# A change to a kernel

A Trainium2 kernel in raw Bass. Each change is traced through the code before it is run; then its result is given, and at the end why.

## The inputs

From the reference program:

~~~python
D_MODEL = 1024
BATCH = 1
SEQ = 256
DEPTH = 2
N_HEADS = 16
HEAD_DIM = D_MODEL // N_HEADS
CONV_WIDTH = 31
D_FF = ((8 * D_MODEL // 3) + 127) // 128 * 128
N_EXPERTS = 8
TOP_K = 2
Q_BLOCK = 128
EPS = 1e-6
N_A_LAYERS = (DEPTH + 1) // 2
N_B_LAYERS = DEPTH - N_A_LAYERS
N_DENSE = (DEPTH + 1) // 2
N_MOE = DEPTH // 2
FORGET_BIAS_MEAN = 2.0
DEPTH_2 = 1
HEAD_DIM_2 = 64
MIX_WIDTH = D_MODEL
ATT_HEADS = 8
GDN_HEADS = 8
ATT_WIDTH = ATT_HEADS * HEAD_DIM_2
GDN_WIDTH = GDN_HEADS * HEAD_DIM_2
MOBA_BLOCK = 256
MOBA_TOPK = 3
MOBA_QCHUNK = 32
GDN_CHUNK = 64
CONV_WIDTH_2 = 4
D_FF_2 = 4 * D_MODEL
REL_BUCKETS = 32
REL_MAX_EXACT = 16
REL_MAX_DIST = 128
IN_SIZES = [ATT_WIDTH, ATT_WIDTH, ATT_WIDTH, 3 * GDN_WIDTH, GDN_WIDTH, GDN_HEADS, GDN_HEADS]
IN_COLS = sum(IN_SIZES)
_drawn_inputs = setup_inputs
def setup_inputs(seed=0):
    out = dict(first_inputs(seed))
    for name, value in second_inputs(seed + 1).items():
        if name != "x":
            out[name + "_2"] = value
    return out
def setup_inputs(seed=0):
    import zlib
    import numpy as np
    out = dict(_drawn_inputs(seed))
    spreads = {}
    factors = {}
    for name, (base, spread) in spreads.items():
        noise = np.random.default_rng([zlib.crc32(name.encode()), seed]).standard_normal(out[name].shape)
        drawn = base * np.exp(spread * noise) if base else spread * noise
        out[name] = __import__('jax').numpy.asarray(drawn.astype(out[name].dtype))
    for name, factor in factors.items():
        out[name] = (out[name] * factor).astype(out[name].dtype)
    return out
~~~

## The kernel

This version passes the check below. Parts that the changes do not touch are left out, as marked.

~~~python
from contextlib import ExitStack
import numpy as np
import concourse.bass as bass
from concourse import mybir
F32 = mybir.dt.float32
I32 = mybir.dt.int32
F32R = mybir.dt.float32r
ALU = mybir.AluOpType
ACT = mybir.ActivationFunctionType
AX = mybir.AxisListType.X
P = 128
D = 1024
SEQ = 256
TT = SEQ // P
DC = D // P
# ... lines 16 to 18 left out
DH = 64
# ... lines 20 to 22 left out
EXPERTS = 8
ATT2 = 512
GH = 8
# ... lines 26 to 31 left out
CONV_DVE = 6
SLOTS = 6
# ... lines 34 to 39 stand in the diff
SPLIT = 3
HALF = UNIT // 2
HALVES = 33
PAIRED = 30
# ... lines 44 to 47 left out
CONST = {n: i * P for i, n in enumerate(CONST_NAMES)}
LEVEL0 = len(CONST_NAMES) * P
IOTA8 = LEVEL0 + LEVELS * P
EPSCOL = IOTA8 + EXPERTS
HK = 384
# ... lines 53 to 59 stand in the diff
    N_VEC += _n
WF, WR, WAB = 0, DC * HEADS, DC * (HEADS + EXPERTS)
# ... lines 62 to 105 left out
def build(nc, dr, out, dbg=None):
    with ExitStack() as ctx:
        def sb(name, cols, dt=F32):
            return ctx.enter_context(nc.sbuf_tensor(name, [P, cols], dt))
        sems = {}
        def S(name):
            if name not in sems:
                sems[name] = ctx.enter_context(nc.semaphore(name))
            return sems[name]
        def sb2(name, cols):
            with nc.sbuf_tensor(name, [P, cols], F32) as plain:
                pass
            return plain, sb(name + "_r", cols, F32R)
        with nc.sbuf_tensor("ring", [P, SLOTS * UNIT], F32) as ring:
            pass
        raw = sb("raw", RAW * UNIT)
# ... lines 122 to 133 stand in the diff
        vec = sb("vec", N_VEC)
        nar = sb("nar", N_NARROW)
        row = sb("row", N_ROW)
        ss = sb("ss", 16)
        mid = sb("mid", 512)
        rt = sb("rt", 512)
        nit = sb("nit", 8, I32)
        ps = [ctx.enter_context(nc.psum_tensor(f"ps{b}", [P, 512], F32)) for b in range(8)]
        X = x_t[:, :].rearrange("p (t d) -> p t d", t=TT)
        H = h_t[:, :].rearrange("p (t d) -> p t d", t=TT)
        HT = ht_t[:, :].rearrange("p (c s) -> p c s", c=DC)
        F3c = f3[:, :].rearrange("p (c s) -> p c s", c=DC)
        def C(name, n=P):
            return cst[:, CONST[name]:CONST[name] + n]
        def V(name, i):
            return vec[:, VEC[name] + i:VEC[name] + i + 1]
        def slot(k):
            return ring[:, k * UNIT:(k + 1) * UNIT]
        pre = Banks([S(f"full{b}") for b in range(8)], [S(f"free{b}") for b in range(8)])
# ... lines 153 to 200 left out
        for tt in range(TT):
# ... lines 202 to 205 left out
        for tt in range(TT):
# ... lines 207 to 210 left out
        for tt in range(TT):
            for j in range(3):
                post.add(("tm", tt, j))
        for tt in range(TT):
# ... lines 215 to 217 left out
        for tt in range(TT):
# ... lines 219 to 222 left out
        for tt in range(TT):
# ... lines 224 to 233 left out
        for tt in range(TT):
# ... lines 235 to 240 left out
        for tt in range(TT):
# ... lines 242 to 247 left out
        for tt in range(TT):
# ... lines 249 to 261 left out
        def filled(eng, B, name):
            b, k = B.at[name]
            eng.wait_ge(B.full[b], k + 1)
            return ps[b]
# ... lines 266 to 284 left out
        U = big[:, 0:DC * UPAD].rearrange("p (c s) -> p c s", c=DC)
        CV = big[:, DC * UPAD:DC * UPAD + DC * SEQ].rearrange("p (c s) -> p c s", c=DC)
        SQ = f1[:, :].rearrange("p (c s) -> p c s", c=DC)
        CVB = f3[:, :].rearrange("p (c s) -> p c s", c=DC)
# ... lines 289 to 291 left out
        DIAG = ([f1[:, t * P:(t + 1) * P] for t in range(16)] + [h_t[:, t * P:(t + 1) * P] for t in range(16)]
                + [big[:, 8192 - (t + 1) * P:8192 - t * P] for t in range(30)])
        assert DC * (UPAD + SEQ) + 30 * P <= 8192 and len(DIAG) == (DC - CONV_DVE) * TAPS
        QZ = big[:, 0:HEADS * SEQ].rearrange("p (h s) -> p h s", s=SEQ)
        PR = big[:, 4096:4096 + 768].rearrange("p (b n) -> p b n", b=2)
        PT = big[:, 4864:4864 + 768].rearrange("p (b n) -> p b n", b=2)
        NL = big[:, 5632:5632 + SEQ]
        FA = big[:, 5888:5888 + 4 * SEQ].rearrange("p (b s) -> p b s", b=4)
        KT = f1[:, :].rearrange("p (c s) -> p c s", s=SEQ)
# ... lines 301 to 315 stand in the diff
        GATI = rt[:, 24:48].rearrange("p (t i) -> p t i", t=TT)
        UP2 = SEQ + TAPS2 - 1
        GU_ = big[:, 0:12 * UP2].rearrange("p (c s) -> p c s", c=12)
        GF = big[:, 3200:3200 + 12 * SEQ].rearrange("p (c s) -> p c s", c=12)
        TM = big[:, 0:3072].rearrange("p (t j n) -> p t j n", t=TT, j=3)
        KB = h_t[:, 0:1024].rearrange("p (t n) -> p t n", t=TT)
        QD = h_t[:, 1024:2048].rearrange("p (t n) -> p t n", t=TT)
# ... lines 323 to 329 left out
        MT = [big[:, 0:1024], SPARE[:, 0:1024]]
# ... lines 331 to 361 left out
        def _(sp):
            sp.dma_start(X, dr["x"].rearrange("(t p) d -> p t d", p=P)).then_inc(S("ld_x"), 16)
            sp.dma_start(cst[:, :], dr["const"]).then_inc(S("ld_const"), 16)
            sp.dma_start(vec[:, :], dr["vec"]).then_inc(S("ld_vec"), 16)
            sp.dma_start(nar[:, :], dr["narrow"]).then_inc(S("ld_narrow"), 16)
            sp.dma_start(row[:, :], dr["rows"].partition_broadcast(P)).then_inc(S("ld_row"), 16)
            sp.dma_start(gb[:, 0:D], dr["gains"][0, :].partition_broadcast(P)).then_inc(S("ld_gb0"), 16)
            sp.dma_start(gb[:, D:2 * D], dr["gains"][1, :].partition_broadcast(P)).then_inc(S("ld_gb1"), 16)
# ... lines 370 to 375 stand in the diff
                cols = UNIT // 2 if n == N_WIN + N_WOUT + N_GU + N_DOWN - 1 else UNIT
                sp.dma_start(slot(k)[:, 0:cols], ws[n, :, 0:cols]).then_inc(S(f"ld_w{k}"), 16)
            def expert_units(i, e):
                for j in range(LOADS):
                    k = j % RAW
                    gone = 2 * (j - RAW) + 2 + RAW if j >= RAW else j + 1
                    sp.wait_ge(S("split"), i * HALVES + gone)
                    h = 2 * j if j < PAIRED // 2 else j + PAIRED // 2
                    at, cols = h % 2 * HALF, UNIT if h < PAIRED else HALF
                    sp.dma_start(raw[:, k * UNIT:k * UNIT + cols],
                                 ws[bass.ds(e * PER_EXPERT + (N_PRE + h // 2), 1), :, at:at + cols].rearrange("a p n -> (a p) n"),
                                 ).then_inc(S(f"ld_e{k}"), 16)
            with sp.Fori(0, EXPERTS) as i:
                expert_units(i, i)
            sp.wait_ge(S("routed"), 1)
            n_items = sp.value_load(nit[0:1, 0:1], min_val=EXPERTS, max_val=EXPERTS + 3)
            with sp.If(n_items > EXPERTS):
# ... lines 393 to 399 stand in the diff
                if n == 0:
                    sp.wait_ge(S("split"), n_items * HALVES + RAW)
                if n == RAW:
                    sp.wait_ge(S("e_used"), n_items * HALVES + SPLIT)
                if n >= POST_SLOTS:
                    sp.wait_ge(S("used_b"), n - POST_SLOTS + 1)
                sp.dma_start(slot(k), ws[POST0 + n, :, :]).then_inc(S(f"ld_b{k}"), 16)
                if n == POST_SLOTS:
                    sp.wait_ge(S("gb1_used"), 1)
                    sp.dma_start(gb[:, D:2 * D], dr["gains"][3, :].partition_broadcast(P)).then_inc(S("ld_gb1"), 16)
            for tt in range(TT):
                sp.wait_ge(S("y_ready"), tt + 1)
                sp.dma_start(out[tt * P:(tt + 1) * P, :], X[:, tt, :]).then_inc(S("stored"), 16)
            sp.wait_ge(S("stored"), 16 * TT)
        @block.gpsimd
        def _(pool):
            nc.gpsimd.memset(U[:, :, 0:TAPS - 1], 0.0).then_inc(S("pad"), 1)
            pool.wait_ge(S("ld_gb0"), 16)
            pool.wait_ge(S("h_ready"), 2)
            for tt in range(TT):
                nc.gpsimd.tensor_tensor(X[:, tt, :], X[:, tt, :], gb[:, 0:D], ALU.add).then_inc(S("gb0_used"), 1)
# ... lines 421 to 428 stand in the diff
            pool.wait_ge(S("hk_ready"), 1)
            pool.dma_start(dr["scratch"], f1[0:GH, 0:HK]).then_inc(S("hk_out"), 16)
            pool.wait_ge(S("hk_out"), 16)
            for h in range(GH):
                src = bass.AP(dr["scratch"].tensor, h * HK, [[1, P], [1, SEQ]])
                pool.dma_start(HKB[:, h, :], src).then_inc(S("hk_in"), 16)
            pool.wait_ge(S("att_done"), 2)
            nc.gpsimd.memset(GU_[:, :, 0:TAPS2 - 1], 0.0).then_inc(S("pad"), 1)
        def norm_act(act, B, u, ready, order, gains):
            for s, v in ready:
                act.wait_ge(s, v)
            if dbg and f"x{u}" in dbg:
                act.dma_start(dbg[f"x{u}"].rearrange("(t p) d -> p t d", p=P), X).then_inc(S("dbg"), 16)
                dbg["n"] = dbg.get("n", 0) + 16
                act.wait_ge(S("dbg"), dbg["n"])
            for tt in range(TT):
                ins = nc.scalar.activation(H[:, tt, :], X[:, tt, :], ACT.Square, accum_out=ss[:, tt:tt + 1])
                ins.then_inc(S("sumsq"), 1)
            act.wait_ge(S("meansq"), order + 1)
            nc.scalar.activation(ss[:, 4:6], ss[:, 2:4], ACT.Sqrt).then_inc(S("root"), 1)
            if gains:
                transposed(act, B, u, gains, 0)
        def transposed(eng, B, u, gains, half):
            for j in range(half, 4, 2):
                bank = filled(eng, B, ("T", u, j))
                for g, (gname, dst) in enumerate(gains):
# ... lines 455 to 463 stand in the diff
        ht_count = {0: 0, 1: 1, 2: 2, 3: 4, 5: 5, 7: 6}
        def norm_dve(dve, ch, B, u, order, gains, normed=True):
            dve.wait_ge(S("sumsq"), 2 * (order + 1))
            nc.vector.tensor_scalar(ss[:, 2:4], ss[:, 0:2], 1.0 / D, EPS, ALU.mult, ALU.add).then_inc(S("meansq"), 1)
# ... lines 468 to 475 stand in the diff
        def pay(ins):
            if owed:
                ins.then_inc(S(owed.pop()), 1)
            return ins
        def norm_pe(pe, B, u, times):
            pe.wait_ge(S("h_ready"), 2 * times)
            for j in range(4):
                bank = opened(pe, B, ("T", u, j))
                for c in range(2 * j, 2 * j + 2):
                    for tt in range(TT):
                        o = (c % 2) * SEQ + tt * P
                        ins = nc.tensor.transpose(bank[:, o:o + P], H[:, tt, c * P:(c + 1) * P], C("ident"))
                        if tt == 0:
                            pay(ins)
                closed(B, ("T", u, j), ins)
# ... lines 491 to 493 left out
        def add_four(dve, B, name, done, final):
            for tt in range(TT):
                for c in range(2):
                    bank = filled(dve, B, (name, tt, c))
                    dst = X[:, tt, c * 512:(c + 1) * 512]
# ... lines 499 to 502 left out
        def queries_act(act, B, name, n):
            bank = filled(act, B, name)
            nc.scalar.activation(QZ[0:DH, 2 * n, :], bank[0:DH, 0:SEQ], ACT.Copy, scale=DH ** -0.5).then_inc(S("q_ready"), 1)
            ins = nc.scalar.activation(QZ[DH:P, 2 * n + 1, :], bank[DH:P, 0:SEQ], ACT.Copy, scale=DH ** -0.5)
            let_go(B, name, ins)
        def attention_act(act, B, a, heads, base):
            for h in range(heads + 2):
# ... lines 510 to 524 left out
                if 1 <= h <= heads:
                    bank = filled(act, B, ("PT", a, h - 1))
                    ins = nc.scalar.activation(PT[:, (h - 1) % 2, :], bank[:, 0:384], ACT.Copy)
# ... lines 528 to 534 left out
        def high_part(act, i, h):
# ... lines 536 to 539 left out
            nc.scalar.activation(half_of(wh, h % SPLIT), raw_half(h), ACT.Copy).then_inc(S("high"), 1)
        def low_part(dve, i, h):
# ... lines 542 to 567 stand in the diff
                nc.scalar.activation(ht_t[:, tt * D:(tt + 1) * D], M2[:, tt, :], ACT.Square,
                                     accum_out=ss[:, tt:tt + 1]).then_inc(S("sumsq"), 1)
            act.wait_ge(S("meansq"), order + 1)
            nc.scalar.activation(ss[:, 4:6], ss[:, 2:4], ACT.Sqrt).then_inc(S("root"), 1)
        def delta_act(act, ch):
# ... lines 573 to 579 stand in the diff
                bank = filled(act, post, ("z", tt))
                ins = nc.scalar.activation(ZS[:, tt, :], bank[:, :], ACT.Silu)
# ... lines 582 to 586 left out
            ch(nc.scalar.activation(BETA, TMP[1], ACT.Exp, scale=-1.0))
            ch(nc.scalar.activation(TMP[2], TMP[0], ACT.Abs))
            ch(nc.scalar.activation(TMP[2], TMP[2], ACT.Exp, scale=-1.0))
# ... lines 590 to 637 left out
        def _(act):
# ... lines 639 to 643 left out
            for i in range(DC):
# ... lines 645 to 649 left out
                if i == 0:
                    act.wait_ge(pre.full[pre.at[("T", 0, 3)][0]], 1)
                for n in range(i * per, min((i + 1) * per, len(DIAG))):
                    w = VEC["w_dw"] + n % TAPS * DC + CONV_DVE + n // TAPS
                    nc.scalar.activation(DIAG[n], C("ident"), ACT.Copy, scale=vec[:, w:w + 1]).then_inc(S("diag"), 1)
# ... lines 655 to 669 left out
            for i in range(DC):
                act.wait_ge(S("ln_y"), i + 1)
                nc.scalar.activation(HT[:, i, :], CV[:, i, :], ACT.Silu, scale=V("ln_g", i),
                                     bias=V("ln_b", i)).then_inc(S("silu_y"), 1)
# ... lines 674 to 680 left out
            norm_act(act, pre, 2, [(S("x_ffn"), 1)], 2, [("mix1", HT), ("kv", F3c)])
            act.wait_ge(S("pad"), 2)
# ... lines 683 to 685 left out
            ins = nc.scalar.activation(FA[0:HEADS, 0, :], bank[0:HEADS, 0:SEQ], ACT.Identity,
                                       bias=V("b_f", 0)[0:HEADS, :])
            s, k = let_go(pre, ("f",), ins)
            act.wait_ge(s, k)
            ch(nc.scalar.activation(FA[0:HEADS, 1, :], FA[0:HEADS, 0, :], ACT.Abs))
# ... lines 691 to 702 stand in the diff
                    w = 512 if s < 5 else 256
                    act.wait_ge(S("e_gu"), i * 12 + (2 * s + 1))
                    nc.scalar.activation(SG[:, s % 2, 0:w], ps[s % 2][:, 0:w], ACT.Silu).then_inc(S("e_silu"), 1)
                def tile_t(s):
                    w = 512 if s < 5 else 256
                    act.wait_ge(S("e_tr"), i * 6 + (s + 1))
                    nc.scalar.activation(ATEH[:, s % 2, 0:w], ps[6][:, 0:w], ACT.Copy).then_inc(S("e_ath"), 1)
                def high(*halves):
                    for h in halves:
                        high_part(act, i, h)
                nc.scalar.activation(mid[0:1, 508:509], cst[0:1, 0:1], ACT.Silu).then_inc(S("e_table"), 1)
                high(0, 1)
# ... lines 715 to 736 stand in the diff
                tile_t(3)
                high(27, 28, 29, 30)
# ... lines 739 to 750 stand in the diff
            delta_act(act, ch)
            mix_act(act, 6)
            norm_act(act, post, 7, [(S("x_mix"), 1)], 7, [("pre_mlp", HT)])
# ... lines 754 to 785 left out
        def route(dve, ch):
# ... lines 787 to 811 left out
            nc.vector.tensor_tensor(t2(5), t2(1), t2(0), ALU.subtract).then_inc(S("gap"), 1)
# ... lines 813 to 849 left out
        def select(dve, dst, i, ahead, done, gate_of):
            if gate_of is None:
                cols = POSI[:, :, 0]
            else:
# ... lines 854 to 859 left out
                cols = CP[:, base:base + 2]
            for tt in range(TT):
                nc.vector.tensor_scalar(dst[:, tt, :], C("iota"), cols[:, tt:tt + 1], None,
                                        ALU.is_equal).then_inc(S(done), 1)
        def mix_dve(dve, ch, name, order, gbn, done):
# ... lines 865 to 871 left out
            dve.wait_ge(S("sumsq"), 2 * (order + 1))
# ... lines 873 to 879 stand in the diff
                ch(nc.vector.tensor_tensor(X[:, tt, :], X[:, tt, :], M2[:, tt, :], ALU.add))
# ... lines 881 to 886 left out
        def per_head(a, tt=None):
            if tt is None:
                return a.unsqueeze(3).to_broadcast([P, TT, GH, DH])
            return a[:, tt, :].unsqueeze(2).to_broadcast([P, GH, DH])
        def delta_dve(dve, ch):
            for n in range(12):
                b, k = post.at[("g", n)]
                dve.wait_ge(post.free[b], k + 1)
                for t in range(TAPS2):
                    w = vec[:, VEC["conv2"] + t * 12 + n:VEC["conv2"] + t * 12 + n + 1]
                    src = GU_[:, n, t:t + SEQ]
# ... lines 898 to 962 left out
            for tt in range(TT):
                for q in range(2):
                    for n in ("KBT", "QDT"):
                        bank = filled(dve, post, (n, tt, q))
                        src = bank[0:DH, :].rearrange("p (h s) -> p h s", s=P)
# ... lines 968 to 995 left out
            for tt in range(TT):
                masked(tt, 0)
                nc.vector.tensor_tensor(by_head(WI[tt]), idb, by_head(CI[tt]), ALU.subtract).then_inc(S(f"wi_first{tt}"), 1)
# ... lines 999 to 1062 left out
        def _(dve):
# ... lines 1064 to 1068 left out
            dve.wait_ge(S("pad"), 1)
# ... lines 1070 to 1073 left out
                ins = nc.vector.scalar_tensor_tensor(U[:, i, TAPS - 1:UPAD], bank[:, 0:SEQ], V("b_in", i),
                                                     SIG[:, i % 2, :], ALU.add, ALU.mult)
# ... lines 1076 to 1078 left out
            def taps(i):
                for t in range(TAPS):
                    acc = (CV, CVB)[t % 2][:, i, :]
                    src, w = U[:, i, t:t + SEQ], vec[:, VEC["w_dw"] + t * DC + i:VEC["w_dw"] + t * DC + i + 1]
# ... lines 1083 to 1113 left out
            dve.wait_ge(S("gb0_used"), 2)
# ... lines 1115 to 1125 left out
            norm_dve(dve, ch, pre, 2, 2, [("mix1", HT), ("kv", F3c)])
            for n in range(DC):
                keys_dve(dve, pre, ("k", n), n)
            for tt in range(TT):
                for c in range(2):
                    bank = filled(dve, pre, ("v", tt, c))
                    ins = nc.vector.tensor_copy(f2[:, tt * D + c * 512:tt * D + (c + 1) * 512], bank[:, :])
# ... lines 1133 to 1137 left out
            ch(nc.vector.scalar_tensor_tensor(FA[0:HEADS, 1, :], FA[0:HEADS, 0, :], 0.0, FA[0:HEADS, 2, :],
                                              ALU.min, ALU.subtract))
            nc.vector.tensor_tensor_scan(NL[0:HEADS, :], FA[0:HEADS, 3, :], FA[0:HEADS, 1, :], 0.0, ALU.mult,
# ... lines 1141 to 1156 stand in the diff
                    w = 512 if s < 5 else 256
                    dve.wait_ge(S("e_gu"), i * 12 + (2 * s + 2))
                    dve.wait_ge(S("e_silu"), i * 6 + (s + 1))
                    nc.vector.tensor_tensor(PRD[:, s % 2, 0:w], ps[2 + s % 2][:, 0:w], SG[:, s % 2, 0:w],
# ... lines 1161 to 1164 left out
                def tile_low(s):
                    w = 512 if s < 5 else 256
                    dve.wait_ge(S("e_ath"), i * 6 + (s + 1))
# ... lines 1168 to 1173 stand in the diff
                low(5, 6)
                product(0)
# ... lines 1176 to 1194 left out
                product(4)
                low(29, 30)
# ... lines 1197 to 1206 stand in the diff
                dst = X[:, tt, c * 512:(c + 1) * 512]
                nc.vector.tensor_tensor(dst, dst, ps[4 + r][:, :], ALU.add).then_inc(S("last_added"), 1)
            dve.wait_ge(S("last_added"), 4)
            dve.sem_inc(S("experts_done"), 1)
            norm_dve(dve, ch, post, 4, 4, None, normed=False)
            dve.wait_ge(S("ld_gb1"), 16)
            for tt in range(TT):
                ch(nc.vector.scalar_tensor_tensor(X[:, tt, :], X[:, tt, :], ss[:, 6 + tt:7 + tt], gb[:, D:2 * D],
# ... lines 1215 to 1240 left out
        def _(pe):
# ... lines 1242 to 1343 left out
            pe.wait_ge(S("pad"), 1)
# ... lines 1345 to 1404 left out
            for tt in range(TT):
                for c in range(DC):
                    ins = nc.tensor.matmul(bank[:, tt * EXPERTS:(tt + 1) * EXPERTS], HT[:, c, tt * P:(tt + 1) * P], wr[:, c, :],
# ... lines 1408 to 1413 left out
            nc.tensor.matmul(bank[:, 0:e8], C("before"), RT[:, 0, :], start=True, stop=True)
            nc.tensor.matmul(bank[:, e8:2 * e8], C("ones"), RT[:, 0, :], start=True, stop=False)
            nc.tensor.matmul(bank[:, e8:2 * e8], C("before"), RT[:, 1, :], start=False, stop=True)
            nc.tensor.matmul(bank[:, 2 * e8:3 * e8], C("ones"), RT[:, 0, :], start=True, stop=False)
            ins = nc.tensor.matmul(bank[:, 2 * e8:3 * e8], C("ones"), RT[:, 1, :], start=False, stop=True)
# ... lines 1419 to 1438 stand in the diff
            pe.wait_ge(S("routed"), 1)
            n_items = pe.value_load(nit[0:1, 0:1], min_val=EXPERTS, max_val=EXPERTS + 3)
            with pe.Fori(0, n_items) as i:
# ... lines 1442 to 1451 left out
                def product(bank, n):
                    per = HALF // n
                    for part in range(DC // per):
                        h, l = (t.rearrange("p (c n) -> p c n", c=per) for t in half_unit())
                        for c in range(per):
                            k = part * per + c
                            first, ins = three(bank[:, 0:n], HTGH[:, k, :], HTGL[:, k, :], h[:, c, :], l[:, c, :],
# ... lines 1459 to 1461 left out
                        if part < DC // per - 1:
                            ins.then_inc(S("e_used"), 1)
                    ins.then_inc(S("e_gu"), 1)
                    owed.append("e_used")
# ... lines 1466 to 1478 stand in the diff
                    n = 4 if s < 5 else 2
                    pe.wait_ge(S("e_prod"), i * 6 + (s + 1))
                    for t in range(n):
                        ins = nc.tensor.transpose(ps[6][:, t * P:(t + 1) * P], PRD[:, s % 2, t * P:(t + 1) * P], ident)
# ... lines 1483 to 1492 stand in the diff
                            for c in range(2):
                                cols = slice(c * 512, (c + 1) * 512)
# ... lines 1495 to 1510 stand in the diff
                        for tt in range(TT):
                            ins = nc.tensor.matmul(ps[7][:, SEQ:SEQ + 1], PX[:, tt, :], rt[:, 400 + tt:401 + tt],
                                                   start=(tt == 0), stop=(tt == TT - 1))
                        ins.then_inc(S("e_misc"), 1)
# ... lines 1515 to 1531 stand in the diff
            ins = nc.tensor.matmul(bank[0:GH, 0:HK], vec[0:BUCKETS, VEC["relb"]:VEC["relb"] + GH], g1[0:BUCKETS, 0:HK], start=True, stop=True)
            closed(post, ("hk",), ins)
            norm_pe(pe, post, 5, 5)
            ht_ready(pe, 5)
            for name in ("q2", "k2"):
                w = unit().rearrange("p (c n) -> p c n", c=DC)
                for i in range(4):
                    ins = feature_tile(post, (name, i), lambda c, i=i: w[:, c, i * P:(i + 1) * P], HT)
                used()
            token_tiles(post, "v2", HT, halves=1)
# ... lines 1542 to 1681 left out
            def outputs(tt):
# ... lines 1683 to 1685 left out
                for h in range(GH):
                    cols = slice(h * DH, (h + 1) * DH)
# ... lines 1688 to 1719 left out
def lay_out(inp):
# ... lines 1721 to 1764 left out
    w2 = inp["w_in_2"][0]
    columns(w2[:, :3 * ATT2 + 4 * ATT2])
    columns(inp["w_out_2"][0])
    columns(inp["w_up_2"][0])
    rows(inp["w_down_2"][0])
    assert n == POST0 + N_POST
    vec = np.zeros((P, N_VEC), np.float32)
    def cols(name, a):
# ... lines 1773 to 1779 stand in the diff
        cols(name, a)
    vec[0:HEADS, VEC["b_f"]] = inp["b_f"]
    vec[0:BUCKETS, VEC["relb"]:VEC["relb"] + GH] = inp["rel_bias_2"].T
    narrow = np.concatenate([ktile(w).reshape(P, -1) for w in
                             (inp["w_kvf"][:, 2 * D:], inp["router_w"][0], w2[:, 7 * ATT2:])], axis=1)
    const, bias = shape_constants()
    return {
        "x": np.ascontiguousarray(inp["x"][0]),
# ... lines 1788 to 1790 left out
        "vec": vec,
# ... lines 1792 to 1798 stand in the diff
    from concourse.bass_utils import run_bass_kernel_spmd
    arrays = lay_out({k: np.asarray(v) for k, v in inputs.items()})
    nc = bacc.Bacc("TRN2", target_bir_lowering=False, num_devices=1)
    dr = {k: nc.dram_tensor("in_" + k, a.shape, F32, kind="ExternalInput").ap() for k, a in arrays.items()}
    dr["scratch"] = nc.dram_tensor("scratch", (GH, HK), F32).ap()
    out = nc.dram_tensor("out", (SEQ, D), F32, kind="ExternalOutput").ap()
    build(nc, dr, out, DEBUG(nc) if DEBUG else None)
    r = run_bass_kernel_spmd(nc, [{"in_" + k: a for k, a in arrays.items()}], core_ids=[0])
    return r.results[0]["out"].reshape(1, SEQ, D)
DEBUG = None
~~~

## The check

Each version is built for the chip and then run in the instruction-level simulator with its race detector on. The run must end, and the outputs must be finite and agree with the reference within bounds. A version can fail by a data race, a semaphore race, a deadlock, NaN or inf, wrong values, a read of memory that it has not written, or a refusal by the build. The simulator fills memory that was never written with NaN and refuses most reads of bytes that still belong to an earlier tile. The race detector takes semaphore waits and drains, with what follows from them, as order. Queue order serves between TensorE's matmuls and transposes, except in the row-tile case below; on another engine it does not order a compute instruction's write after an earlier compute instruction's read, whatever the distance. It also counts as data races, when nothing orders them, two engines on one PSUM bank and 32-partition quadrant, reads included; two matmuls from different row tiles of one tiling mode into one bank and quadrant; and two Pool instructions in which different Q7 cores both read or both write the same 16 partitions, the cores being counted from each operand's start partition. A wait on an engine's compute instruction covers its earlier compute instructions. Most reads of SBUF or PSUM bytes last written under another tensor's name are refused, padding included.

## Change 1, to the kernel above

~~~diff
--- before.py
+++ after.py
@@ -34,6 +34,7 @@
 POST_SLOTS = 4
 UNIT = 4096
 N_WIN, N_WOUT, N_GU, N_DOWN, N_Q, N_KV, N_O = 4, 2, 11, 6, 2, 4, 2
+NATIVE = N_WIN + N_WOUT
 N_PRE = N_WIN + N_WOUT + N_GU + N_DOWN + N_Q + N_KV + N_O
 PER_EXPERT = 17
 RAW = 3
@@ -53,7 +54,7 @@
 N_CONST = EPSCOL + 1
 VEC = {}
 N_VEC = 0
-for _name, _n in [("mix0", DC), ("ffn0", DC), ("mix1", DC), ("ffn1", DC), ("kv", DC), ("b_in", 2 * DC),
+for _name, _n in [("mix0", DC), ("ffn0", DC), ("mix1", DC), ("kv", DC), ("b_in", 2 * DC),
                   ("w_dw", TAPS * DC), ("b_dw", DC), ("ln_g", DC), ("ln_b", DC), ("pre_mix", DC),
                   ("pre_mlp", DC), ("conv2", TAPS2 * 12), ("b_f", 1), ("relb", GH)]:
     VEC[_name] = N_VEC
@@ -122,12 +123,12 @@
         wh = sb("wh", SPLIT * HALF, F32R)
         wl = sb("wl", SPLIT * HALF, F32R)
         x_t = sb("x_t", TT * D)
-        h_t = sb("h_t", TT * D)
+        h_t, h_r = sb2("h_t", TT * D)
         ht_t = sb("ht_t", DC * SEQ)
-        big = sb("big", 8192)
+        big, big_r = sb2("big", 8192)
         f1, f1_r = sb2("f1", 2048)
         f2, f2_r = sb2("f2", 2048)
-        f3 = sb("f3", 2048)
+        f3, f3_r = sb2("f3", 2048)
         g1 = sb("g1", 2048)
         gb = sb("gb", 2 * D)
         cst = sb("cst", N_CONST)
@@ -301,15 +302,17 @@
         HKB = big[:, 2048:4096].rearrange("p (h s) -> p h s", s=SEQ)
         HTGH = f1_r[:, 0:1024].rearrange("p (c s) -> p c s", s=P)
         HTGL = f1_r[:, 1024:2048].rearrange("p (c s) -> p c s", s=P)
-        HTn = big[:, 1024:2048].rearrange("p (c s) -> p c s", s=P)
+        GH_ = f3_r[:, :].rearrange("p (t d) -> p t d", t=TT)
+        GL_ = h_r[:, :].rearrange("p (t d) -> p t d", t=TT)
         SG = big[:, 2048:3072].rearrange("p (b n) -> p b n", b=2)
         PRD = big[:, 3072:4096].rearrange("p (b n) -> p b n", b=2)
         ATEH = f2_r[:, 0:1024].rearrange("p (b n) -> p b n", b=2)
         ATEL = f2_r[:, 1024:2048].rearrange("p (b n) -> p b n", b=2)
-        YS = big[:, 5120:6144]
-        PG = big[:, 6144:6400].rearrange("p (t s) -> p t s", t=TT)
+        YSH = big_r[:, 4096:5120]
+        YSL = big_r[:, 5120:6144]
+        PG = big_r[:, 6144:6400].rearrange("p (t s) -> p t s", t=TT)
         PX = big[:, 6400:6656].rearrange("p (t s) -> p t s", t=TT)
-        PTX = big[:, 6656:6912]
+        PTX = big_r[:, 6656:6912]
         GS = big[:, 6912:6913]
         CP = big[:, 6920:6924]
         POSI = rt[:, 0:24].rearrange("p (t i) -> p t i", t=TT)
@@ -370,6 +373,9 @@
             sp.dma_start(g1[0:BUCKETS, 0:2 * HK], dr["bias"]).then_inc(S("ld_bias"), 16)
             ws = dr["ws"]
             for n in range(N_PRE):
+                if n == NATIVE:
+                    sp.wait_ge(S("gb0_used"), 2)
+                    sp.dma_start(gb[:, 0:D], dr["gains"][4, :].partition_broadcast(P)).then_inc(S("ld_gb0"), 16)
                 k = (n - N_PRE) % SLOTS
                 if n >= SLOTS:
                     sp.wait_ge(S("used"), n - SLOTS + 1)
@@ -393,7 +399,7 @@
                 with sp.Fori(EXPERTS, n_items) as i:
                     e = sp.value_load(nit[0:1, bass.ds(i - (EXPERTS - 1), 1)], min_val=0, max_val=EXPERTS - 1)
                     expert_units(i, e)
-            sp.wait_ge(S("gb0_used"), 2)
+            sp.wait_ge(S("h_ready"), 8)
             sp.dma_start(gb[:, 0:D], dr["gains"][2, :].partition_broadcast(P)).then_inc(S("ld_gb0"), 16)
             for n in range(N_POST):
                 k = n % POST_SLOTS
@@ -421,8 +427,7 @@
             pool.wait_ge(S("x_ffn"), 1)
             nc.gpsimd.memset(big[:, 0:HEADS * SEQ], 0.0).then_inc(S("pad"), 1)
             pool.wait_ge(S("att_done"), 1)
-            nc.gpsimd.memset(YS, 0.0).then_inc(S("pad"), 1)
-            nc.gpsimd.memset(PTX, 0.0).then_inc(S("pad"), 1)
+            nc.gpsimd.memset(PTX.bitcast(F32), 0.0).then_inc(S("pad"), 1)
             nc.gpsimd.memset(GS, 0.0).then_inc(S("pad"), 1)
             pool.wait_ge(S("experts_done"), 1)
             nc.gpsimd.memset(big[:, 0:GH * SEQ], 0.0).then_inc(S("pad"), 1)
@@ -455,9 +460,11 @@
                     for c in range(2 * j, 2 * j + 2):
                         src = bank[:, (c % 2) * SEQ:(c % 2 + 1) * SEQ]
                         if half == 0:
-                            ins = nc.scalar.activation(dst[:, c, :], src, ACT.Copy, scale=V(gname, c))
+                            ins = nc.scalar.activation(dst[:, c, :], src, ACT.Copy, scale=V(gname, c) if gname else 1.0)
+                        elif gname:
+                            ins = nc.vector.tensor_scalar(dst[:, c, :], src, V(gname, c), None, ALU.mult)
                         else:
-                            ins = nc.vector.tensor_scalar(dst[:, c, :], src, V(gname, c), None, ALU.mult)
+                            ins = nc.vector.tensor_copy(dst[:, c, :], src)
                         ins.then_inc(S("ht_act" if half == 0 else "ht_dve"), 1)
                 eng.wait_ge(S("ht_act" if half == 0 else "ht_dve"), ht_count[u] * 4 + (j // 2 + 1) * 2 * len(gains))
                 eng.sem_inc(B.free[B.at[("T", u, j)][0]], 1)
@@ -468,8 +475,14 @@
             dve.wait_ge(S("root"), order + 1)
             ch(nc.vector.reciprocal(ss[:, 6:8], ss[:, 4:6]))
             if normed:
+                if u == 3:
+                    dve.wait_ge(S("ld_gb0"), 32)
                 for tt in range(TT):
-                    nc.vector.tensor_scalar(H[:, tt, :], X[:, tt, :], ss[:, 6 + tt:7 + tt], None, ALU.mult).then_inc(S("h_ready"), 1)
+                    if u == 3:
+                        ins = nc.vector.scalar_tensor_tensor(H[:, tt, :], X[:, tt, :], ss[:, 6 + tt:7 + tt], gb[:, 0:D], ALU.mult, ALU.mult)
+                    else:
+                        ins = nc.vector.tensor_scalar(H[:, tt, :], X[:, tt, :], ss[:, 6 + tt:7 + tt], None, ALU.mult)
+                    ins.then_inc(S("h_ready"), 1)
             if gains:
                 transposed(dve, B, u, gains, 1)
         owed = []
@@ -542,26 +555,27 @@
             dve.wait_ge(S("high"), i * HALVES + (h + 1))
             nc.vector.tensor_tensor(half_of(wl, h % SPLIT), raw_half(h), half_of(wh, h % SPLIT).bitcast(F32),
                                     ALU.subtract).then_inc(S("split"), 1)
-        def item_tokens(dve, n):
-            nc.vector.tensor_copy(HTGH, HTn).then_inc(S("e_hh"), 1)
-            dve.wait_ge(S("e_hh"), n)
-            nc.vector.tensor_tensor(HTGL, HTn, HTGH.bitcast(F32), ALU.subtract).then_inc(S("e_htg"), 1)
         def item_output(act, i):
             act.wait_ge(S("e_used"), i * HALVES + SPLIT)
             act.wait_ge(S("e_miscfree"), i * 7 + 2)
             for c in range(2):
-                nc.scalar.activation(YS[:, c * 512:(c + 1) * 512], ps[4 + c][:, :], ACT.Copy,
-                                     scale=GS).then_inc(S("e_ys"), 1)
-        def gather_act(act, i, r):
-            for half in ((0, 1) if r == 0 else (r // 2 - 1,)):
-                m = half + 1 if r == 0 else i * 7 + (2 + 2 * (half + 1))
-                act.wait_ge(S("e_misc"), m)
-                if r:
-                    act.wait_ge(S("e_htg"), i + 1)
-                for c in range(4 * half, 4 * half + 4):
-                    ins = nc.scalar.activation(HTn[:, c, :], ps[7][:, (c % 4) * P:(c % 4 + 1) * P], ACT.Copy,
-                                               scale=V("ffn1", c))
-                ins.then_inc(S("e_miscfree"), 1)
+                nc.scalar.activation(YSH[:, c * 512:(c + 1) * 512], ps[4 + c][:, :], ACT.Copy,
+                                     scale=GS).then_inc(S("e_ysh"), 1)
+        def output_low(dve, i):
+            for c in range(2):
+                dve.wait_ge(S("e_ysh"), i * 2 + (c + 1))
+                cols = slice(c * 512, (c + 1) * 512)
+                nc.vector.scalar_tensor_tensor(YSL[:, cols], ps[4 + c][:, :], GS, YSH[:, cols].bitcast(F32),
+                                               ALU.mult, ALU.subtract).then_inc(S("e_ys"), 1)
+        def gathered(t, half):
+            return t[:, 4 * half:4 * half + 4, :].rearrange("p c s -> p (c s)")
+        def gather_act(act, misc, half):
+            act.wait_ge(S("e_misc"), misc)
+            nc.scalar.activation(gathered(HTGH, half), ps[7][:, :], ACT.Copy).then_inc(S("e_hh"), 1)
+        def gather_low(dve, n, half):
+            dve.wait_ge(S("e_hh"), n)
+            nc.vector.tensor_tensor(gathered(HTGL, half), ps[7][:, :], gathered(HTGH, half).bitcast(F32),
+                                    ALU.subtract).then_inc(S("e_miscfree"), 1)
         def mix_act(act, order):
             for tt in range(TT):
                 act.wait_ge(S("m_ready"), 2 * (order // 2 - 3) + tt + 1)
@@ -573,7 +587,7 @@
             for n in range(12):
                 bank = filled(act, post, ("g", n))
                 if n == 0:
-                    act.wait_ge(S("pad"), 7)
+                    act.wait_ge(S("pad"), 6)
                 ins = nc.scalar.activation(GU_[:, n, TAPS2 - 1:UP2], bank[:, 0:SEQ], ACT.Copy)
                 let_go(post, ("g", n), ins)
             for tt in range(TT):
@@ -691,12 +705,16 @@
             ch(nc.scalar.activation(FA[0:HEADS, 1, :], FA[0:HEADS, 1, :], ACT.Exp, scale=-1.0))
             nc.scalar.activation(FA[0:HEADS, 2, :], FA[0:HEADS, 1, :], ACT.Ln, bias=1.0).then_inc(S("f_ln"), 1)
             attention_act(act, pre, 0, HEADS, 0)
-            norm_act(act, pre, 3, [(S("x_att"), 1)], 3, [("ffn1", HT)])
+            norm_act(act, pre, 3, [(S("x_att"), 1)], 3, [(None, HT)])
             act.wait_ge(S("gap"), 1)
             nc.scalar.activation(rt[:, 60:62], rt[:, 58:60], ACT.Exp).then_inc(S("gap_exp"), 1)
-            gather_act(act, 0, 0)
+            for tt in range(TT):
+                act.wait_ge(S("h_ready"), 7 + tt)
+                nc.scalar.activation(GH_[:, tt, :], H[:, tt, :], ACT.Copy).then_inc(S("tok_high"), 1)
+            for half in range(2):
+                gather_act(act, half + 1, half)
             act.wait_ge(S("routed"), 1)
-            act.wait_ge(S("pad"), 5)
+            act.wait_ge(S("pad"), 4)
             n_items = act.value_load(nit[0:1, 0:1], min_val=EXPERTS, max_val=EXPERTS + 3)
             with act.Fori(0, n_items) as i:
                 def silu(s):
@@ -715,22 +733,17 @@
                 item_output(act, i)
                 high(2, 3, 4)
                 silu(0)
-                high(5, 6)
-                gather_act(act, i, 2)
-                high(7, 8)
+                high(5, 6, 7, 8)
                 silu(1)
                 tile_t(0)
-                high(9, 10)
-                gather_act(act, i, 4)
-                high(11, 12)
-                high(13, 14)
+                high(9, 10, 11, 12, 13, 14)
                 silu(2)
                 tile_t(1)
                 high(15, 16, 17, 18, 19, 20)
                 silu(3)
                 tile_t(2)
                 high(21, 22, 23, 24, 25, 26)
-                act.wait_ge(S("e_misc"), i * 7 + (2 + 7))
+                act.wait_ge(S("e_misc"), i * 7 + (2 + 5))
                 nc.scalar.activation(PTX, ps[7][:, 0:SEQ], ACT.Copy).then_inc(S("e_ptx"), 1)
                 nc.scalar.activation(GS, ps[7][:, SEQ:SEQ + 1], ACT.Copy).then_inc(S("e_miscfree"), 1)
                 silu(4)
@@ -739,12 +752,14 @@
                 silu(5)
                 tile_t(4)
                 high(31)
+                gather_act(act, i * 7 + (2 + 6), 0)
                 high(32)
+                gather_act(act, i * 7 + (2 + 7), 1)
                 tile_t(5)
             item_output(act, n_items)
             norm_act(act, post, 4, [(S("experts_done"), 1)], 4, None)
             norm_act(act, post, 5, [(S("x_first"), 1)], 5, [("pre_mix", HT)])
-            act.wait_ge(S("pad"), 6)
+            act.wait_ge(S("pad"), 5)
             for n in range(4):
                 queries_act(act, post, ("q2", n), n)
             attention_act(act, post, 1, GH, HEADS)
@@ -873,7 +888,7 @@
             nc.vector.tensor_scalar(ss[:, 2:4], ss[:, 0:2], 1.0 / D, EPS, ALU.mult, ALU.add).then_inc(S("meansq"), 1)
             dve.wait_ge(S("root"), order + 1)
             ch(nc.vector.reciprocal(ss[:, 6:8], ss[:, 4:6]))
-            dve.wait_ge(S(f"ld_gb{gbn}"), 32)
+            dve.wait_ge(S(f"ld_gb{gbn}"), 48 - 16 * gbn)
             for tt in range(TT):
                 ch(nc.vector.scalar_tensor_tensor(M2[:, tt, :], M2[:, tt, :], ss[:, 6 + tt:7 + tt],
                                                   gb[:, gbn * D:(gbn + 1) * D], ALU.mult, ALU.mult))
@@ -1141,16 +1156,22 @@
                                          ALU.subtract).then_inc(S("nl_ready"), 1)
             attention_dve(dve, ch, pre, 0, HEADS, 0)
             add_four(dve, pre, "wo", "x_att", None)
-            norm_dve(dve, ch, pre, 3, 3, [("ffn1", HT)])
+            norm_dve(dve, ch, pre, 3, 3, [(None, HT)])
+            for tt in range(TT):
+                dve.wait_ge(S("tok_high"), tt + 1)
+                if tt == 0:
+                    for j in range(4):
+                        filled(dve, pre, ("T", 3, j))
+                nc.vector.tensor_tensor(GL_[:, tt, :], H[:, tt, :], GH_[:, tt, :].bitcast(F32), ALU.subtract).then_inc(S("tok_low"), 1)
             route(dve, ch)
             select(dve, PG, 0, 0, "e_pg", None)
-            dve.wait_ge(S("e_miscfree"), 2)
-            item_tokens(dve, 1)
+            for half in range(2):
+                gather_low(dve, half + 1, half)
             n_items = dve.value_load(nit[0:1, 0:1], min_val=EXPERTS, max_val=EXPERTS + 3)
             with dve.Fori(0, n_items) as i:
                 def scatter(r):
                     tt, c = r // 2, r % 2
-                    dve.wait_ge(S("e_misc"), i * 7 + (2 + (1, 3, 5, 6)[r]))
+                    dve.wait_ge(S("e_misc"), i * 7 + (2 + r + 1))
                     dst = X[:, tt, c * 512:(c + 1) * 512]
                     nc.vector.tensor_tensor(dst, dst, ps[7][:, :], ALU.add).then_inc(S("e_miscfree"), 1)
                 def product(s):
@@ -1168,6 +1189,7 @@
                     nc.vector.tensor_tensor(ATEL[:, s % 2, 0:w], ps[6][:, 0:w], ATEH[:, s % 2, 0:w].bitcast(F32),
                                             ALU.subtract).then_inc(S("e_at"), 1)
                 low(0, 1)
+                output_low(dve, i)
                 select(dve, PG, i, 1, "e_pg", (i, 0))
                 low(2, 3, 4)
                 scatter(0)
@@ -1197,10 +1219,11 @@
                 tile_low(4)
                 low(31)
                 product(5)
+                gather_low(dve, i * 2 + 3, 0)
                 low(32)
+                gather_low(dve, i * 2 + 4, 1)
                 tile_low(5)
-                dve.wait_ge(S("e_miscfree"), i * 7 + (2 + 7))
-                item_tokens(dve, i + 2)
+            output_low(dve, n_items)
             for r in range(4):
                 tt, c = r // 2, r % 2
                 dve.wait_ge(S("last_full"), r + 1)
@@ -1419,20 +1442,21 @@
             closed(pre, ("pos",), ins)
             def gather(half, free_from, pg):
                 pe.wait_ge(S("e_pg"), pg)
-                if half or free_from is not None:
+                if free_from is not None:
                     pe.wait_ge(S("e_miscfree"), free_from)
                 for c in range(4 * half, 4 * half + 4):
-                    for tt in range(TT):
-                        ins = nc.tensor.matmul(ps[7][:, (c % 4) * P:(c % 4 + 1) * P], H[:, tt, c * P:(c + 1) * P], PG[:, tt, :],
-                                               start=(tt == 0), stop=(tt == TT - 1))
-                        if tt == 0:
+                    for n, (tt, part) in enumerate(((0, GH_), (1, GH_), (0, GL_), (1, GL_))):
+                        ins = nc.tensor.matmul(ps[7][:, (c % 4) * P:(c % 4 + 1) * P], part[:, tt, c * P:(c + 1) * P], PG[:, tt, :],
+                                               start=(n == 0), stop=(n == 3))
+                        if n == 0:
                             pay(ins)
                 ins.then_inc(S("e_misc"), 1)
             for b in range(8):
                 pe.wait_ge(pre.free[b], pre.uses[b])
+            pe.wait_ge(S("tok_low"), 2)
             gather(0, None, 2)
             gather(1, 1, 2)
-            pe.wait_ge(S("pad"), 5)
+            pe.wait_ge(S("pad"), 4)
             for n in range(4):
                 ins = nc.tensor.matmul(ps[4 + n // 2][:, (n % 2) * SEQ:(n % 2 + 1) * SEQ], PTX[:, 0:P], PTX, start=True, stop=True)
             ins.then_inc(S("e_used"), SPLIT)
@@ -1466,13 +1490,13 @@
                 def misc(r):
                     pe.wait_ge(S("e_miscfree"), i * 7 + (2 + r))
                 def scatter(n):
-                    misc((0, 2, 4, 5)[n])
+                    misc(n)
                     if n == 0:
                         pe.wait_ge(S("e_ys"), i * 2 + 2)
-                    for c in range(2):
-                        ins = nc.tensor.matmul(ps[7][:, c * 256:(c + 1) * 256], PTX[:, (n // 2) * P:(n // 2 + 1) * P],
-                                               YS[:, (n % 2) * 512 + c * 256:(n % 2) * 512 + (c + 1) * 256], start=True, stop=True)
-                        if c == 0:
+                    for part in (YSH, YSL):
+                        ins = nc.tensor.matmul(ps[7][:, :], PTX[:, (n // 2) * P:(n // 2 + 1) * P],
+                                               part[:, (n % 2) * 512:(n % 2 + 1) * 512], start=part is YSH, stop=part is YSL)
+                        if part is YSH:
                             pay(ins)
                     ins.then_inc(S("e_misc"), 1)
                 def transposes(s):
@@ -1483,10 +1507,12 @@
                         if t == 0:
                             pay(ins)
                     ins.then_inc(S("e_tr"), 1)
-                def down_step(s):
+                def down_step(s, between=None):
                     n = 4 if s < 5 else 2
                     pe.wait_ge(S("e_at"), i * 6 + (s + 1))
                     for part in range(n // 2):
+                        if part and between:
+                            between()
                         h, l = (t.rearrange("p (f n) -> p f n", f=2) for t in half_unit())
                         for f in range(2):
                             t = 2 * part + f
@@ -1495,16 +1521,16 @@
                                 first, ins = three(ps[4 + c][:, :], ATEH[:, s % 2, t * P:(t + 1) * P],
                                                    ATEL[:, s % 2, t * P:(t + 1) * P], h[:, f, cols], l[:, f, cols],
                                                    s == 0 and t == 0, s == 5 and t == n - 1)
-                                if t == 0 and c == 0:
+                                if t == 0 and c == 0 and owed:
                                     pay(first)
                         ins.then_inc(S("e_used"), 1)
-                pe.wait_ge(S("e_htg"), i + 1)
+                misc(0)
                 for s in range(6):
                     product(ps[s % 2], 512 if s < 5 else 256)
                     if s < 4:
                         scatter(s)
                     if s == 4:
-                        misc(6)
+                        misc(4)
                         pe.wait_ge(S("e_px"), i * 2 + 2)
                         for tt in range(TT):
                             pay(nc.tensor.transpose(ps[7][:, tt * P:(tt + 1) * P], PX[:, tt, :], ident))
@@ -1515,17 +1541,20 @@
                     if s:
                         transposes(s - 1)
                     product(ps[2 + s % 2], 512 if s < 5 else 256)
-                    if s < 2:
-                        gather(s, i * 7 + (2 + 1 + 2 * s), i * 2 + 4)
-                    if s:
+                    if s == 5:
+                        gather(0, i * 7 + (2 + 5), i * 2 + 4)
+                        down_step(4, lambda: gather(1, i * 7 + (2 + 6), i * 2 + 4))
+                    elif s:
                         down_step(s - 1)
                 transposes(5)
                 down_step(5)
             pe.wait_ge(S("e_ys"), n_items * 2 + 2)
             pe.wait_ge(S("e_miscfree"), n_items * 7 + 2)
             for n in range(4):
-                nc.tensor.matmul(ps[4 + n][:, :], PTX[:, (n // 2) * P:(n // 2 + 1) * P], YS[:, (n % 2) * 512:(n % 2 + 1) * 512],
-                                 start=True, stop=True).then_inc(S("last_full"), 1)
+                for part in (YSH, YSL):
+                    ins = nc.tensor.matmul(ps[4 + n][:, :], PTX[:, (n // 2) * P:(n // 2 + 1) * P], part[:, (n % 2) * 512:(n % 2 + 1) * 512],
+                                           start=part is YSH, stop=part is YSL)
+                ins.then_inc(S("last_full"), 1)
             pe.wait_ge(S("experts_done"), 1)
             pe.wait_ge(S("ld_bias"), 16)
             bank = opened(pe, post, ("hk",))
@@ -1773,7 +1802,7 @@
         a = a.reshape(-1, P).T
         vec[:, VEC[name]:VEC[name] + a.shape[1]] = a
     for name, a in [("mix0", inp["mix_norm"][0]), ("ffn0", inp["ffn_norm"][0]), ("mix1", inp["mix_norm"][1]),
-                    ("ffn1", inp["ffn_norm"][1]), ("kv", inp["kv_norm"]), ("b_in", inp["conv_b_in"][0]),
+                    ("kv", inp["kv_norm"]), ("b_in", inp["conv_b_in"][0]),
                     ("w_dw", inp["conv_w_dw"][0]), ("b_dw", inp["conv_b_dw"][0]), ("ln_g", inp["conv_ln_g"][0]),
                     ("ln_b", inp["conv_ln_b"][0]), ("pre_mix", inp["pre_mix_norm_2"][0]),
                     ("pre_mlp", inp["pre_mlp_norm_2"][0]), ("conv2", inp["conv_w_2"][0])]:
@@ -1792,7 +1821,7 @@
         "narrow": np.ascontiguousarray(narrow),
         "rows": np.concatenate([inp["router_b"][0], inp["A_log_2"][0], inp["dt_bias_2"][0], inp["gdn_norm_w_2"][0]]),
         "gains": np.stack([inp["conv_b_out"][0], inp["final_norm"], inp["post_mix_norm_2"][0],
-                           inp["post_mlp_norm_2"][0]]),
+                           inp["post_mlp_norm_2"][0], inp["ffn_norm"][1]]),
     }
 def kernel(**inputs):
     import concourse.bacc as bacc
~~~

### Trace

1. Hunks, in order.
- `NATIVE = 6` is added, and the `ffn1` vector columns are removed.
- `h_t`, `big` and `f3` become `sb2` pairs with f32r aliases.
- New views: `GH_` (`f3_r`), `GL_` (`h_r`), `YSH`/`YSL`/`PG`/`PTX` (`big_r`). `HTn` and `YS` go.
- SP: a third load into `gb[:, 0:D]` (`ld_gb0`) at n == 6, and the later one now waits on `h_ready` 8.
- Pool: the `YS` memset is removed, so `pad` loses one.
- `transposed` and `norm_dve` handle no gain name and a gain multiply for u == 3.
- The helpers `output_low`, `gather_act` and `gather_low` are new or rewritten (`e_ysh`, `e_ys`, `e_hh`, `e_miscfree`, ps4, ps5, ps7).
- ACT main: `tok_high` copies are added and the gathers move to the end of an item.
- `mix_dve` waits for 48 or 32 on `ld_gb`.
- DVE main: `GL_` subtraction (`tok_low`), `output_low`, `gather_low`.
- PE: four-part gather, two-part scatter, `between` in `down_step`, two-part last scatter.
- Host: `gains` gains a fifth row and `ffn1` leaves `vec`.

2. Aliases and space. `sb2` opens the plain tensor, closes it and allocates the same column count under `_r`, so no bytes are added. `YSH` spans 4096..5120, `YSL` 5120..6144, `PG` 6144..6400, `PX` 6400..6656, `PTX` 6656..6912 and `GS` 6912. They are disjoint. `PTX` is first written by the Pool memset of `PTX.bitcast(F32)`, under the same tensor as its PE read.

3. Is `gb[:, 0:D]` overwritten too early? SP at n == 6 waits for `gb0_used` 2, which Pool posts on its two adds that read `gb`. Those need `ld_gb0` 16 and `h_ready` 2 from the first norm; units 0 to 5 are issued already, so no visible cycle forms there. `ld_gb0` then reaches 32, which `norm_dve` awaits for u == 3. The `gains[2]` load waits for `h_ready` 8. Norms 0, 1, 2 and 3 give 2 each, so 8 means that both multiplies have read the gain. It brings 48; `48 - 16 * gbn` gives 48 for gbn 0 and 32 for gbn 1. The counts agree.

4. `pad`: U gives 1, QZ 2, PTX 3, GS 4, the memset after the experts 5, `GU_` 6. The waits became 4 (ACT and PE), 5 and 6. They match.

5. Is the `GL_` write over H safe? `GL_` is `h_r`, the bytes of H. DVE waits for `tok_high` tt + 1, posted by the ACT copy that reads `H[:, tt, :]`, and for all four `filled(dve, pre, ("T", 3, j))`, posted after PE's transposes of H. That covers both readers. The next matter is whether the ACT copy is ever reached.

6. ACT's sequence is printed without a gap after `attention_act(act, pre, 0, HEADS, 0)`:
- `norm_act(act, pre, 3, ..., [(None, HT)])`
- `act.wait_ge(S("gap"), 1)`
- the Exp into `rt[:, 60:62]`
- the loop over tt with `wait_ge(S("h_ready"), 7 + tt)` and `GH_` copy `.then_inc(S("tok_high"), 1)`.
Thus `tok_high` is 0 until `gap` reaches 1.

7. DVE's sequence is also printed without a gap:
- `norm_dve(dve, ch, pre, 3, 3, [(None, HT)])`
- the loop over tt, starting `dve.wait_ge(S("tok_high"), tt + 1)`
- `route(dve, ch)`.
The `gap` increment stands in `route`: `nc.vector.tensor_tensor(t2(5), t2(1), t2(0), ALU.subtract).then_inc(S("gap"), 1)`. The name is per use, not per call, and the increment is 1.

8. Run by hand. ACT finishes its half of norm 3: `sumsq` 8, `meansq` 4, `root` 4. DVE posts `h_ready` 7 and 8, and both transpose halves drain. ACT then sits at `gap` ≥ 1 with `gap` = 0. DVE sits at `tok_high` ≥ 1 with `tok_high` = 0. The first can move only when DVE enters `route`, and the second only when ACT passes `gap`. Each engine has one instruction stream with its own program counter, as the Trainium skill's architecture overview says, so neither can pass its own wait. Could another engine post `gap`? The printed increment is a VectorE instruction inside `route`, the only one shown, and the gap value is computed from logits that `route` prepares. Before the change ACT's wait on `gap` was harmless, since DVE went straight from `norm_dve` to `route`. Nothing conditional stands on the path, so this happens on every schedule. PE meanwhile can do the router matmuls, but then stands behind route outputs and `tok_low`.

9. Remaining places, briefly. Item counts: `e_misc` gets four scatters, one PTX transpose group and two gathers, 7 in all. `e_miscfree` gets four DVE adds, one from GS and two from `gather_low`, 7 in all, on a base of 2. For i = 0, `gather(0, 7, 4)` waits for 2 + 5, and `between` waits for 8, after the first `gather_low`. For i = 7 the same offsets give 56 and 57. `gather_low` awaits `e_hh` 2i + 3 and 2i + 4, and two were posted before the loop.

10. `output_low`: `e_ysh` i*2 + c + 1 keeps DVE off ps4 while ACT reads it; ACT is then on ps5. PE rewrites ps4 in `down_step(0)`, behind `e_at`, which comes from `tile_low(0)`, later on DVE than `output_low`. HTGH is overwritten at the item's end only after `e_misc` from gathers issued behind the last product; matmuls complete in program order by the Trainium skill's TensorE page. `owed` may be empty in `down_step(4)` after `gather(0)` paid, and `and owed` allows for that.

11. Weighing. The operands of the new instructions are ordinary SBUF and PSUM reads by ACT, DVE and PE, with at most one PSUM input on each DVE instruction. The gain algebra holds: H carries `ffn_norm[1]` before both the router and the gather. The certain fault is the crossed pair of waits, `gap` on ACT ahead of `tok_high`, and `tok_high` on DVE ahead of `route`. It is met before the expert loop starts. The forecast is a deadlock.

Verdict before the run: it deadlocks (chance of passing: 3 in 100).

### Result

The version deadlocked.

~~~text
DeadlockException: Deadlock detected!
simulate(): machine quiescent with 11 timeline(s) still parked — deadlock:
  Core 0: DVE waits for ACT, ACT waits for DVE.
  The program has branches, so an instruction said to be still to come may never run.
  Core 0: DVE is stuck at I-2619 (EventSemaphore, just before kernel.py:1165): tok_high (Sem193) is 0 and must be >= 1. ACT I-1036 (Activation, kernel.py:713) would add 1, but comes 1 instruction after I-1034, where ACT is stuck; 1 more instruction would add to it.
  Core 0: ACT is stuck at I-1034 (Activation, kernel.py:710): gap (Sem191) is 0 and must be >= 1. DVE I-2649 (TensorTensor, kernel.py:827) would add 1, but comes 16 instructions after I-2619, where DVE is stuck.
  Core 0: SP is stuck at I-7675 (FusedRegOps, just before kernel.py:391): split (Sem148) is 3 and must be >= 5. DVE I-2769 (TensorTensor, kernel.py:556) would add 1, but comes 75 instructions after I-2619, where DVE is stuck; 32 more instructions would add to it.
  Core 0: PE is stuck at I-
~~~

## Trying a fix

Step 8 found this fault: ACT I-1034 is the `gap` wait at 0, ahead of its `tok_high` copy I-1036; DVE I-2619 is the `tok_high` wait, ahead of `gap` producer I-2649. SP's `split` follows; PE's entry is cut. The `GH_` copies must precede `gap`.

~~~diff
--- before.py
+++ after.py
@@ -707,9 +707,9 @@
             attention_act(act, pre, 0, HEADS, 0)
             norm_act(act, pre, 3, [(S("x_att"), 1)], 3, [(None, HT)])
+            for tt in range(TT):
+                act.wait_ge(S("h_ready"), 7 + tt)
+                nc.scalar.activation(GH_[:, tt, :], H[:, tt, :], ACT.Copy).then_inc(S("tok_high"), 1)
             act.wait_ge(S("gap"), 1)
             nc.scalar.activation(rt[:, 60:62], rt[:, 58:60], ACT.Exp).then_inc(S("gap_exp"), 1)
-            for tt in range(TT):
-                act.wait_ge(S("h_ready"), 7 + tt)
-                nc.scalar.activation(GH_[:, tt, :], H[:, tt, :], ACT.Copy).then_inc(S("tok_high"), 1)
             for half in range(2):
                 gather_act(act, half + 1, half)
~~~

The copies now need only `h_ready` 7 and 8, which `norm_dve` posts before DVE waits for `tok_high`; DVE then reaches `route` and posts `gap`. No count or address changes. The expert loop ran nowhere yet, so a race or a second deadlock there may show: its seven `e_misc` and `e_miscfree` steps per item agree on paper, but left-out lines place some scatters. A pass is likelier than not. Chance of passing: 77 in 100.

The patched version passed the check.

The pass confirms that the crossed waits are gone and that no further fault showed in the simulator; the patched version was not run on a chip. The patch cures the fault and gives up nothing, since `gap` cannot rise before DVE has both `tok_high` counts. The forecast's "The expert loop ran nowhere yet" is false: SP was stuck at `split` ≥ 5, its fourth load of the first expert. Its "must precede" is too strong: on the printed lines, DVE's `GL_` loop placed after `route(dve, ch)` would uncross the waits too, though that order was not run. The counts were not tested one by one.

## Why change 1 failed

The rule that decides it: a wait blocks everything behind it in its engine's stream, and each engine has its own instruction stream and program counter, as the Trainium skill's architecture overview states. A chip would hang too, since the waits are unsatisfiable there; no chip run shows it.

The trace in hindsight. Steps 6 to 8 decided it, and they hold. Recounted: `h_ready` 7 and 8, `pad` 1 to 6, 7 increments per item on `e_misc` and `e_miscfree`, and gather waits 7 and 8 for item 0, 56 and 57 for item 7. Step 8 rested on the printed `gap` increment although parts of `route` are left out; the message, with `gap` at 0, bears it out. The patched version keeps the printed code checked in steps 9 and 10, and its pass supports those counts in the simulator.

To carry over. When a change adds a handshake between engines, write out each engine's waits and increments in order and check that no increment stands behind a wait that can be met, directly or through further engines, only after that increment has been received.
